# A change to a kernel

A Trainium2 kernel in raw Bass. Each change is traced through the code before it is run; then its result is given, and at the end why.

## The inputs

From the reference program:

~~~python
D_MODEL = 1024
BATCH = 1
SEQ = 256
DEPTH = 2
HEAD_DIM = 64
BLOCK = 128
LRU_WIDTH = D_MODEL // 2
LRU_BLOCKS = 8
LRU_BLOCK = LRU_WIDTH // LRU_BLOCKS
CONV_WIDTH = 4
LRU_C = 8.0
FOX_HEADS = (D_MODEL // 2) // HEAD_DIM
DIL_HEADS = (D_MODEL // 2) // HEAD_DIM
DIL_PATTERN = ((128, 1), (512, 4), (2048, 16))
SWA_Q_HEADS = (D_MODEL // 2) // HEAD_DIM
SWA_KV_HEADS = 2
SWA_WINDOW = 128
MEM_LEN = 256
XA_HEADS = 4
XA_HEAD_DIM = D_MODEL // XA_HEADS
D_FF = 4 * D_MODEL
ROPE_THETA = 10000.0
EPS = 1e-6
N_EVEN = (DEPTH + 1) // 2
N_ODD = DEPTH // 2
FOX_W = FOX_HEADS * HEAD_DIM
DIL_W = DIL_HEADS * HEAD_DIM
SWA_QW = SWA_Q_HEADS * HEAD_DIM
SWA_KW = SWA_KV_HEADS * HEAD_DIM
AB_IN = 2 * LRU_WIDTH + 3 * FOX_W + FOX_HEADS
AB_MIX = LRU_WIDTH + FOX_W
CD_IN = 3 * DIL_W + SWA_QW + 2 * SWA_KW
CD_MIX = DIL_W + SWA_QW
DEPTH_2 = 1
GRID_W = 64
N_Q_HEADS = 8
N_KV_HEADS = 2
ATTN_WIDTH = N_Q_HEADS * HEAD_DIM
KV_WIDTH = N_KV_HEADS * HEAD_DIM
Q_BLOCK = 128
DN_HEADS = 8
def setup_inputs(seed=0):
    out = dict(first_inputs(seed))
    for name, value in second_inputs(seed + 1).items():
        if name != "x":
            out[name + "_2"] = value
    return out
def setup_inputs(seed=0):
    import zlib
    import numpy as np
    out = dict(_drawn_inputs(seed))
    spreads = {}
    factors = {'lru_b_a': 8.0,
     'lru_b_i': 3.425,
     'cd_sink': 8.0,
     'xa_norm': 3.073,
     'b_ada_2': 5.005,
     'norm1_w_2': 3.358,
     'q_norm_w_2': 8.0,
     'k_norm_w_2': 8.0,
     'dn_norm_w_2': 7.719,
     'norm2_w_2': 3.332}
    for name, (base, spread) in spreads.items():
        noise = np.random.default_rng([zlib.crc32(name.encode()), seed]).standard_normal(out[name].shape)
        drawn = base * np.exp(spread * noise) if base else spread * noise
        out[name] = __import__('jax').numpy.asarray(drawn.astype(out[name].dtype))
    for name, factor in factors.items():
        out[name] = (out[name] * factor).astype(out[name].dtype)
    return out
~~~

## The kernel

This version passes the check below. Parts that the changes do not touch are left out, as marked.

~~~python
import itertools
import math
from contextlib import ExitStack
import numpy as np
import concourse.bass as bass
from concourse import mybir
F32 = mybir.dt.float32
ALU = mybir.AluOpType
ACT = mybir.ActivationFunctionType
AX = mybir.AxisListType
P = 128
S = 256
D = 1024
DC = D // P
# ... lines 15 to 18 left out
NE = 16
CAP = 2 * S // NE
# ... lines 21 to 25 left out
UNIT = DC * 512
NB = 32
COLS = {}
NCOL = 0
# ... lines 30 to 38 left out
NCON = 0
# ... lines 40 to 93 left out
def dense_units(a):
    ada_units = {}
    units = []
# ... lines 97 to 135 left out
def program(nc, a, out, plan):
    ctx = ExitStack()
    with ctx:
        def sb(name, n):
            return ctx.enter_context(nc.sbuf_tensor(name, [P, n], F32))
        def sem(name):
            return ctx.enter_context(nc.semaphore(name))
        ring = sb("ring", SLOTS * UNIT)
        xTt, hTt, side = sb("xT", DC * S), sb("hT", DC * S), sb("side", 2080)
        cols, cons, small_w = sb("cols", NCOL), sb("cons", NCON), sb("small_w", 64 + 256 + 128)
        arena, lru_w_, rtp = sb("arena", 13104), sb("lru_w", 1024), sb("root_pairs", 1024)
        more, rt, rs, sml = sb("more", 1280), sb("root", S), sb("rstd", S), sb("sml", 856)
        extra = sb("extra", UNIT)
        pb = ctx.enter_context(nc.psum_tensor("pb", [P, 8, 512], F32))
# ... lines 150 to 161 left out
        ident, ones, eps = con("ident"), con("ones"), con("eps")
# ... lines 163 to 166 left out
        xT, hT, memT = view(xTt, 0, DC, S), view(hTt, 0, DC, S), view(side, 0, DC, S)
# ... lines 168 to 214 left out
        hgT, yq, PGq = view(side, 512, 2, P), view(side, 1024, S), view(side, 1280, S)
# ... lines 216 to 223 left out
        csil, modc, g1s, g2s, wq8, hgt1 = small(8), small(48), small(8), small(8), small(1), small(8)
# ... lines 225 to 233 left out
        units = [(a["w_dense"][u], *size) for u, size in enumerate(plan[0])]
# ... lines 235 to 279 left out
        filled = [sem(f"bank_filled{i}") for i in range(8)]
# ... lines 281 to 283 left out
        x_in, mem_in, out_sent = sem("x_loaded"), sem("mem_loaded"), sem("out_sent")
# ... lines 285 to 319 left out
        fin_dve, fin_act = sem("result_chunks_vector"), sem("result_chunks_scalar")
        last_part = [sem(f"last_unit_part{i}_loaded") for i in range(4)]
# ... lines 322 to 330 left out
        marks = [0] * 8
# ... lines 332 to 336 left out
        for _s, _h in STAGES:
            FIRST_HEAD[_s] = sum(HEADS[s] for s in FIRST_HEAD)
        CAUSAL = {"fox": "m_fox", "dil": "m_dil", "swa": "m_swa"}
        FOX = [("fox", p) for p in range(4)]
        CD = [(stage, p) for stage in ("dil", "swa") for p in range(4)]
        WIDE = ("xa0", "xa1")
        FINISHED = (0, 1, 2, 3, 6, 7, 4, 5)
        HALF = (slice(0, 4), slice(4, 8))
# ... lines 345 to 350 stand in the diff
        SUMS_OF_UP = {1: ("s1", "s3", "s2", "s4")}
        def sum_count(layer, i, which):
            return 4 * (7 * layer + i - 1) + SUMS_OF_UP.get(i, ("s1", "s2", "s3", "s4")).index(which) + 1
        def weight_sums(layer, which, n):
            return 4 * (5 * layer + FIVE.index(which)) + n
# ... lines 356 to 367 left out
        def wide_sum(k):
            return wsum[2][:, k, :] if k < 3 else rs[:, :]
# ... lines 370 to 379 left out
        decays = ring[:, ASLOT * UNIT + 3584:ASLOT * UNIT + 4096]
# ... lines 381 to 384 left out
        def copied(eng, *names):
            for name in names:
                b, _, use = fillings[name]
                eng.wait_ge(freed[b], use)
# ... lines 389 to 398 left out
        def _(pe):
            at, bank, hs = [0], [0], [0]
            def fill(name, b=None):
                if b is None:
                    b = bank[0]
                    bank[0] = (b + 1) % 4
                if taken[b]:
                    pe.wait_ge(freed[b], taken[b])
                taken[b] += 1
                fillings[name] = (b, None, taken[b])
                return pb[:, b, :]
            def mark(ins, name, complete=True, u=None):
                b, _, use = fillings[name]
                marks[b] += 1
                ins.then_inc(filled[b], 1)
                if complete:
                    fillings[name] = (b, marks[b], use)
                if u is not None:
                    unit_read[u] = (b, marks[b])
            def take():
                while at[0] in ada_units:
                    at[0] += 1
                u = at[0]
                at[0] += 1
                if u in (NDENSE + ESLOT.index(R0), NDENSE + ESLOT.index(GSLOT)):
                    pe.wait_ge(halves_in, 32)
                if u < len(units) - 1:
                    pe.wait_ge(loaded[slot_of[u]], {SLOTS + 2: 32, SLOTS + 3: 48, SLOTS + 5: 96}.get(slot_of[u], 16) * nth[u])
                return slot_ap(u), u
            def mm(o, l, r, st, sp):
                return nc.tensor.matmul(o, l, r, start=st, stop=sp)
# ... lines 430 to 636 left out
            def grouped_attention(ready):
# ... lines 638 to 645 left out
                def turn(p):
                    for e in range(2):
# ... lines 648 to 650 left out
                        for kb in range(2):
                            for qb in range(2):
                                c = kb * S + qb * P
                                last = nc.tensor.transpose(ps[:, c:c + P], grouped(p, e)[0][:, qb, kb * P:(kb + 1) * P], ident)
# ... lines 655 to 666 left out
                for p in range(4):
# ... lines 668 to 670 left out
                    turn(p)
                    if p < 3:
                        scores(p + 1)
                    gates(n, 2, 4)
                    gates(n, 3, 4)
# ... lines 676 to 681 stand in the diff
                ps = fill(f"gu{e}", e % 2)
                for m in range(4):
                    if e == 0 and m == 1:
                        copied(pe, "xe00_second")
                    if m == 2 and between is not None:
# ... lines 687 to 692 stand in the diff
                        for q in range(4):
                            last = mm(ps[quad(q), :], xe[m // 2][:, 2 * (m % 2) + k, rows_:rows_ + CAP], w[k][:, 512 * q:512 * q + 512],
                                      m == 0 and k == 0, m == 3 and k == 1)
                    mark(last, f"gu{e}", m == 3, u)
            def turn_gates(e):
                pe.wait_ge(PG_ready, e + 1)
                ps = fill(f"pg{e}", 2)
                for t in range(TT):
                    last = nc.tensor.transpose(ps[:, t * P:(t + 1) * P], Pq[:, t * P:(t + 1) * P], ident)
                mark(last, f"pg{e}")
            def turn_hidden(e):
                pe.wait_ge(hg_ready, e + 1)
                ps = fill(f"ht{e}", 2)
                for c in range(2):
                    last = nc.tensor.transpose(ps[:, c * P:(c + 1) * P], hg[:, c * P:(c + 1) * P], ident)
                mark(last, f"ht{e}")
            def down(e):
                copied(pe, f"ht{e}")
                ps = fill(f"dn{e}", 3)
                for m in range(2):
                    w, u = take()
                    for i in range(4):
                        f = 4 * m + i
                        if u == NDENSE + ONCE:
# ... lines 717 to 724 stand in the diff
                                      f == 0, f == 7)
                    mark(last, f"dn{e}", m == 1, u)
            def combine(e):
                copied(pe, f"dn{e}", f"pg{e}")
# ... lines 729 to 748 stand in the diff
                u = at[0]
                at[0] += 1
                w = slot_ap(u)
                ps = [fill(f"ab_u{b}") for b in range(2)]
                for k in range(DC):
# ... lines 754 to 759 left out
                    for b in range(2):
                        for j in range(2):
                            last = nc.tensor.matmul(ps[b][:, j * S:(j + 1) * S], w[:, k, (2 * b + j) * P:(2 * b + j + 1) * P], raw_x[:, k, :],
                                                    start=k == 0 and j == 0, stop=k == DC - 1, skip_group_check=True)
# ... lines 764 to 768 left out
            for i in range(20):
                nc.tensor.matmul(pb[:, 3, 0:P], epsm, epsm, start=True, stop=True)
# ... lines 771 to 775 left out
            for k in range(DC):
                ready(k)
                last = mm(ps[0:8, 0:S], w_f[:, k, :], hT[:, k, :], k == 0, k == DC - 1)
            mark(last, "ab_f")
            columns("ab_gate", hT)
# ... lines 781 to 799 left out
            def cross_columns(layer, which, banks, middle=None):
# ... lines 801 to 810 left out
                for x in "1567423":
# ... lines 812 to 823 left out
                    for f in range(2):
                        for k in range(4):
# ... lines 826 to 828 left out
                            last = nc.tensor.matmul(ps[b][:, o:o + P], lhs[x][:, k, f * P:(f + 1) * P], rhs[x][:, k, :],
                                                    start=x in "156" and f == 0 and k == 0, stop=x not in "15" and k == 3,
                                                    skip_group_check=True)
# ... lines 832 to 881 left out
            def up_columns(layer, i, ready):
# ... lines 883 to 892 left out
                for x in "1567423":
# ... lines 894 to 905 left out
                    for f in range(2):
                        for k in range(4):
# ... lines 908 to 910 left out
                            last = nc.tensor.matmul(ps[b][:, o:o + P], lhs[x][:, k, f * P:(f + 1) * P], rhs[x][:, k, :],
                                                    start=x in "156" and f == 0 and k == 0, stop=x not in "15" and k == 3,
                                                    skip_group_check=True)
                    mark(last, name, True, u if x == "3" else None)
                    product_done["up", layer, i, x] = (banks[b], marks[banks[b]])
            def mlp(layer):
# ... lines 917 to 922 left out
                for i in range(8):
# ... lines 924 to 936 left out
                    for n in order:
# ... lines 938 to 944 left out
                        for k in range(4):
                            last = nc.tensor.matmul(pq[j[0]][:, FEAT[j[1]]], rows_[l](k), cols_[r](k),
                                                    start=g == 0 and k == 0 and n < 4, stop=g == 3 and k == 3,
                                                    skip_group_check=True)
# ... lines 949 to 961 left out
            def mixer_columns(which, banks, middle=None):
# ... lines 963 to 971 left out
                for x in "1567423":
# ... lines 973 to 984 left out
                    for f in range(2):
                        for k in range(4):
# ... lines 987 to 989 left out
                            last = nc.tensor.matmul(ps[b][:, o:o + P], lhs[x][:, k, f * P:(f + 1) * P], rhs[x][:, k, :],
                                                    start=x in "156" and f == 0 and k == 0, stop=x not in "15" and k == 3,
                                                    skip_group_check=True)
# ... lines 993 to 1382 left out
            for t in range(TT):
                last = nc.tensor.transpose(ps[0:NE, t * P:(t + 1) * P], aff[:, t, :], ident)
            mark(last, "affT")
            turn_row(1, 1)
            for q in range(4):
                fill(f"sum{q}", 4 + q)
# ... lines 1389 to 1391 left out
            for name, n, src in (("selM", 1, rw[3]), ("selT", 2, rw[2])):
                ps = fill(name)
                pe.wait_ge(sel_ready, n)
                for t in range(TT):
                    last = nc.tensor.transpose(ps[:, 16 * t:16 * t + 16], src[:, t * P:(t + 1) * P], ident[0:NE, 0:NE])
# ... lines 1397 to 1408 left out
                mark(last, "xe00_second" if g == i == 0 else f"xe{g}{i}")
            gather(0, 0, 3)
            for e in range(NE):
                gate_up(e, (lambda: gather(0, 1, 2)) if e == 0 else None)
                if e % EG == EG - 1 and e < NE - 1:
# ... lines 1414 to 1422 stand in the diff
            return pb[:, b, :], freed[b]
        def pairs(ps):
            return ps.rearrange("p (a b) -> p a b", a=2)
        def fours(ps):
            return ps.rearrange("p (a b) -> p a b", a=4)
        @block.sync
        def _(sp):
# ... lines 1430 to 1453 left out
            def load_quarters(places, at):
                for t, where, n in places:
                    sp.dma_start(t[:, where:where + n], units[NDENSE + TWICE][0][:, at:at + n]).then_inc(loaded[SLOTS + 5], 16)
                    at += n
            sp.dma_start(xT, a["xT"].rearrange("(c p) t -> p c t", p=P)).then_inc(x_in, 16)
            order = list(range(len(units)))
            order.insert(NDENSE + ESLOT.index(TSLOT), order.pop(NDENSE - 1))
            for u in order:
                w, nr, ncol = units[u]
                if u == 2:
                    sp.dma_start(lru_w_[:, :], a["lru_w"]).then_inc(lru_w_in, 16)
                    sp.dma_start(cons[:, EARLY:NCON], a["cons"][:, EARLY:NCON]).then_inc(late_in, 16)
# ... lines 1466 to 1472 left out
                if u == GATES_AT - 4:
                    sp.dma_start(extra[:, :], units[NDENSE][0]).then_inc(loaded[XSLOT], 16)
# ... lines 1475 to 1482 left out
                if u == NDENSE + ESLOT.index(SLOTS):
                    sp.wait_ge(dn_ready, 2)
                    load_quarters(QUARTERS[:4], 0)
                    sp.dma_start(cons[:, LAST:NCON], units[NDENSE + ESLOT.index(SLOTS + 2)][0][:, UNIT // 2:UNIT]).then_inc(loaded[SLOTS + 2], 16)
                    sp.dma_start(cons[:, DEAD:DEAD + 1024], units[NDENSE + ONCE][0][:, 0:1024]).then_inc(loaded[SLOTS + 3], 16)
                if u == NDENSE + ESLOT.index(LSLOT):
                    sp.wait_ge(mg_ready, 4)
                    sp.dma_start(half_unit(NDENSE + ESLOT.index(GSLOT), 1), units[NDENSE + ESLOT.index(GSLOT)][0][:, UNIT // 2:UNIT]).then_inc(halves_in, 16)
                if u == NDENSE + ESLOT.index(R0):
                    full(sp, "wo1_0")
                    sp.dma_start(half_unit(u, 0), w[:, 0:UNIT // 2]).then_inc(halves_in, 16)
                if before in ada_units:
                    sp.wait_ge(ada_ready, ada_units[before] + 1)
                elif before is not None:
                    b, m = unit_read[before]
                    sp.wait_ge(filled[b], m)
# ... lines 1499 to 1502 left out
                if u == NDENSE + ONCE:
                    full(sp, "h2_11")
                    load_quarters(QUARTERS[4:], sum(n for _, _, n in QUARTERS[:4]))
# ... lines 1506 to 1510 left out
                if u == NDENSE + ESLOT.index(SLOTS + 2):
                    sp.dma_start(arena[:, 8192:8192 + UNIT // 2], w[:, 0:UNIT // 2]).then_inc(loaded[SLOTS + 2], 16)
                    continue
                if u == NDENSE + ESLOT.index(R0):
                    sp.dma_start(half_unit(u, 1), w[:, UNIT // 2:UNIT]).then_inc(loaded[slot_of[u]], 16)
                    continue
                if u == NDENSE + ESLOT.index(GSLOT):
                    sp.dma_start(half_unit(u, 0), w[:, 0:UNIT // 2]).then_inc(loaded[slot_of[u]], 16)
                    continue
                if slot_of[u] == SLOTS + 2:
                    for i, half_ in enumerate(slot_ap(u)):
                        sp.dma_start(half_, w[:, i * UNIT // 2:(i + 1) * UNIT // 2]).then_inc(loaded[SLOTS + 2], 16)
# ... lines 1523 to 1525 left out
                if u == 0:
                    for i in range(4):
                        part = slice(i * UNIT // 4, (i + 1) * UNIT // 4)
                        sp.dma_start(t[:, at:at + UNIT][:, part], w[:, part]).then_inc(first_part[i] if i < 3 else loaded[slot_of[u]], 16)
                elif u < len(units) - 1:
                    sp.dma_start(t[:, at:at + n], w[:, 0:n]).then_inc(loaded[slot_of[u]], 16)
                else:
                    for i in range(4):
                        part = slice(i * UNIT // 4, (i + 1) * UNIT // 4)
                        sp.dma_start(t[:, at:at + UNIT][:, part], w[:, part]).then_inc(last_part[i], 16)
                if before in (up_unit[0, 0], up_unit[1, 0]):
                    full(sp, "norm_mlp0" if before == up_unit[0, 0] else "norm_mlp1")
# ... lines 1538 to 1548 stand in the diff
            pool.wait_ge(filled[b], done)
            pool.wait_ge(mn_ready, 9)
            for c in range(DC):
                nc.gpsimd.tensor_scalar(raw(c), memT[:, c, :], col("mem_norm1", c), None, ALU.mult).then_inc(mn_ready, 1)
            pool.wait_ge(pads, 2)
            nc.gpsimd.memset(s_R, 0.0).then_inc(one_ready, 1)
# ... lines 1555 to 1557 left out
            pool.wait_ge(filled[b], m)
# ... lines 1559 to 1587 left out
        def _(act):
            def fn(o, i, f, **kw):
                return nc.scalar.activation(o, i, f, **kw)
# ... lines 1591 to 1595 left out
            def copy(name, dst, src=lambda ps: ps, scale=1.0):
                ps, free = full(act, name)
                fn(dst, src(ps), ACT.Copy, scale=scale).then_inc(free, 1)
# ... lines 1599 to 1605 left out
            def pair_squares(tag, gain=None):
                for i in range(4):
                    copied(act, f"{tag}{i // 2}_{i % 2}")
                    if gain is not None:
                        fn(raw(2 * i + 1), xT[:, 2 * i + 1, :], ACT.Copy, scale=gain(2 * i + 1)).then_inc(raw_act, 1)
                    fn(sq[:, 2 * i:2 * i + 2, :], xT[:, 2 * i:2 * i + 2, :], ACT.Square).then_inc(norm_sq, 2)
            def root(tag):
                ps, free = full(act, f"norm_{tag}")
                fn(rt[:, :], ps[:, 0:S], ACT.Sqrt, scale=1.0 / D, bias=eps).then_inc(free, 1)
# ... lines 1615 to 1617 left out
            def shift(at):
                for c in range(DC):
                    shifted[0] += 1
                    act.wait_ge(hs_ready, shifted[0])
                    fn(hT[:, c, :], hT[:, c, :], ACT.Identity, bias=modc[:, at + c:at + c + 1]).then_inc(h_ready, 1)
# ... lines 1623 to 1625 left out
            def gates(n):
                ps, free = full(act, f"sg{n // 2}_{n % 2}")
                dst = (sga, sgd)[n // 4]
                fn(dst[:, 2 * (n % 4):2 * (n % 4) + 2, :], pairs(ps), ACT.Tanh, scale=0.5).then_inc(free, 1)
# ... lines 1630 to 1693 left out
            act.dma_start(cons[:, 0:EARLY], a["cons"][:, 0:EARLY]).then_inc(small_in, 16)
# ... lines 1695 to 1728 left out
            def mem_squares(i):
                if i in (1, 2):
                    act.wait_ge(mem_in, 16)
                    c = 4 * i - 4
                    fn(hT[:, c:c + 4, :], memT[:, c:c + 4, :], ACT.Square).then_inc(norm_sq, 4)
# ... lines 1734 to 1736 left out
            def first_block(layer, which):
                b, m = product_done["cross", layer, which, "1"]
                act.wait_ge(filled[b], m)
                fn(block_of(layer, which)[1], pairs(pb[:, b, :])[:, 0, :].rearrange("p (f t) -> p f t", f=2), ACT.Copy).then_inc(q1_copied, 1)
            def last_block(layer, which):
                b, _, use = fillings[f"x{which}{layer}_0"]
                act.wait_ge(out_ready, blocks_out_of(layer, which, 2))
                fn(block_of(layer, which)[0], pairs(pb[:, b, :])[:, 0, :].rearrange("p (f t) -> p f t", f=2), ACT.Copy).then_inc(freed[b], 1)
            def cross(layer, added):
# ... lines 1746 to 1753 left out
                for i in range(2):
                    b, m = product_done["value", layer, i, 0]
                    act.wait_ge(filled[b], m)
                    fn(vt[:, 0, 512 * i:512 * i + S], pb[:, b, 0:S], ACT.Copy).then_inc(vp_ready, 1)
# ... lines 1758 to 1761 left out
            def up_squares(layer, i):
                n = 7 * layer + i - 1
                fills = [fillings[f"up{layer}_{i}_{j}"] for j in range(3)]
                def product(x):
                    b, m = product_done["up", layer, i, x]
                    act.wait_ge(filled[b], m)
# ... lines 1768 to 1775 left out
                def square(z, f, t):
                    fn(hid[:, 4 * i + 2 * f:4 * i + 2 * f + 2, TOK[t]], pairs(z), ACT.Square).then_inc(hid_ready, 1)
                product("1")
                act.wait_ge(hid_ready, hid_count(layer, i - 1))
                fn(uz[0], pb[:, fills[0][0], FEAT[0]], ACT.Copy).then_inc(p1_copied, 1)
# ... lines 1781 to 1791 left out
            def mlp(layer):
                pair_squares(f"xo{layer}_", lambda c: col(f"mlp_norm{layer}", c))
                root(f"mlp{layer}")
                for n in range(2):
                    copied(act, f"up{layer}_0_{n}")
                    fn(hid[:, 2 * n:2 * n + 2, :], pairs(hrelu[:, n, :]), ACT.Square).then_inc(hid_ready, 1)
                for i in range(1, 8):
                    up_squares(layer, i)
                for i in range(2):
# ... lines 1801 to 1803 left out
                    act.wait_ge(filled[b], m)
                    ps = pb[:, b, :]
                    fn(quarters[0], ps[:, FEAT[0]], ACT.Copy).then_inc(q_copied, 1)
                    for c in FINISHED[4 * i:4 * i + 4]:
                        copied(act, f"dn{layer}_{c // 4}_{c % 4}")
                        if layer == 0:
                            fn(raw(c), xT[:, c, :], ACT.Copy, scale=col("cd_norm", c)).then_inc(raw_act, 1)
                            fn(sq[:, c, :], xT[:, c, :], ACT.Square).then_inc(norm_sq, 1)
                        else:
                            fn(sq[:, c, :], xT[:, c, :], ACT.Square)
                            fn(raw(c), xT[:, c, :], ACT.Square, scale=col("final_norm", c)).then_inc(norm_sq, 2)
# ... lines 1815 to 1817 left out
            def first_of_mixer(which, scale):
                b, m = product_done["mixer", which, "1"]
                act.wait_ge(filled[b], m)
                fn(mixer_block(which)[1], pb[:, b, FEAT[0]].rearrange("p (f t) -> p f t", f=2), ACT.Copy, scale=scale).then_inc(m1_copied, 1)
            def last_of_mixer(which, scale):
                b, _, use = fillings[f"cd_{which}0"]
                act.wait_ge(mout_ready, 2 * (MIXER.index(which) // 2) + 2)
                fn(mixer_block(which)[0], pb[:, b, FEAT[0]].rearrange("p (f t) -> p f t", f=2), ACT.Copy, scale=scale).then_inc(freed[b], 1)
            def swap_halves(r):
                for p in range(0, P, 32):
                    other = p + 32 if p % 64 == 0 else p - 32
                    fn(ROTATED[r][p:p + 32], zr[other:other + 32, 2 * r:2 * r + 2, :], ACT.Copy).then_inc(swapped, 1)
# ... lines 1830 to 1838 left out
            act.wait_ge(filled[b], m)
            fn(vt[:, 0, FEAT[0]], pb[:, b, FEAT[0]], ACT.Copy).then_inc(mv_copied, 1)
# ... lines 1841 to 1851 left out
            fn(rt[:, :], ps[:, 0:S], ACT.Sqrt, scale=1.0 / D, bias=eps2).then_inc(free, 1)
            ps, free = full(act, "norm_final")
            fn(raw(1), ps[:, 0:S], ACT.Sqrt, scale=1.0 / D, bias=eps).then_inc(free, 1)
# ... lines 1855 to 1922 left out
            for i in range(2):
                ps, _ = full(act, f"dz{i}")
                fn(dzt[:, 2 * i:2 * i + 2, :], pairs(ps), ACT.Tanh, scale=0.5).then_inc(dzt_ready, 1)
# ... lines 1926 to 1958 left out
            for c in range(DC):
# ... lines 1960 to 1962 left out
                fn(sq[:, c, :], xT[:, c, :], ACT.Square).then_inc(norm_sq, 1)
            copy("router_parts", rs[:, :], lambda ps: ps[:, 0:S])
            ps, _ = full(act, "router")
            fn(root_tok, ps[:, 32:34], ACT.Sqrt, scale=1.0 / D, bias=eps).then_inc(rt_root, 1)
# ... lines 1967 to 1974 left out
            def gathered(g, i):
                ps, free = full(act, f"xe{g}{i}")
                for c in range(4):
# ... lines 1978 to 1981 left out
                    ins = fn(xe[i][:, c, :], ps[:, c * P:(c + 1) * P], ACT.Identity, bias=modc[:, 24 + k:25 + k])
                ins.then_inc(free, 1)
            copy("gt2_rows", rs[:, :], lambda ps: ps[:, 0:S])
            gathered(0, 0)
            for e in range(NE):
                ps, _ = full(act, f"gu{e}")
                fn(tg, ps[:, 0:S], ACT.Tanh, scale=0.5).then_inc(eth_ready, 1)
                if e % EG == EG - 1 and e < NE - 1:
                    gathered(1 + e // EG, 0)
# ... lines 1991 to 1999 stand in the diff
            steps = [0]
            def link(ins):
                steps[0] += 1
                ins.then_inc(dve_step, 1)
                dve.wait_ge(dve_step, steps[0])
            def invert(tag):
                copied(dve, f"norm_{tag}")
                link(V.reciprocal(rs[:, :], rt[:, :]))
            def by_rstd(n):
                return rs[:, :].unsqueeze(1).broadcast_to([P, n, S])
            def norm(tag, gain, dst=None, signal=None):
                invert(tag)
                for c in range(DC):
                    V.scalar_tensor_tensor((hT if dst is None else dst)[:, c, :], xT[:, c, :], gain(c), rs[:, :],
                                           ALU.mult, ALU.mult).then_inc(h_ready if signal is None else signal, 1)
            def shifted_norm(tag, gain):
                invert(tag)
                for c in range(DC):
                    V.scalar_tensor_tensor(hT[:, c, :], xT[:, c, :], gain[:, c:c + 1], rs[:, :], ALU.mult, ALU.mult
                                           ).then_inc(hs_ready, 1)
            def add(tag, gain=None):
                for i in range(4):
                    name = f"{tag}{i // 2}_{i % 2}"
                    ps, free = full(dve, name)
                    V.tensor_tensor(xT[:, 2 * i:2 * i + 2, :], xT[:, 2 * i:2 * i + 2, :], pairs(ps), ALU.add).then_inc(free, 1)
                    if gain is not None:
                        copied(dve, name)
                        V.tensor_scalar(raw(2 * i), xT[:, 2 * i, :], gain(2 * i), None, ALU.mult).then_inc(raw_ready, 1)
# ... lines 2028 to 2074 left out
            def grouped_attention(between):
                h0 = FIRST_HEAD["gqa"]
                for p in range(4):
                    for e in range(2):
                        n = h0 + 2 * p + e
                        ps, free = full(dve, f"s{n}")
                        V.tensor_reduce(grouped(p, e)[1], pairs(ps), AX.X, ALU.max, negate=True).then_inc(mx_ready, 1)
# ... lines 2082 to 2090 left out
            def attention(stage, between=None):
                h0, heads = FIRST_HEAD[stage], HEADS[stage]
                def row_max(h):
                    n = h0 + h
                    ps, free = full(dve, f"s{n}")
                    V.tensor_reduce(nmx[:, n % 2, :], pairs(ps), AX.X, ALU.max, negate=True).then_inc(mx_ready, 1)
# ... lines 2097 to 2115 left out
            for c in range(DC):
                V.tensor_scalar(raw_x[:, c, :], xT[:, c, :], col("ab_norm", c), None, ALU.mult).then_inc(raw_x_ready, 1)
# ... lines 2118 to 2132 left out
            for i in range(2):
                ps, free = full(dve, f"ab_u{i}")
                dve.wait_ge(pads, 1)
                V.tensor_tensor(up[:, 2 * i:2 * i + 2, 3:3 + S], pairs(ps), by_rstd(2), ALU.mult).then_inc(free, 1)
# ... lines 2137 to 2176 left out
            def sum_memory():
# ... lines 2178 to 2180 left out
                V.tensor_tensor(hT[:, 0, :], hT[:, 0, :], hT[:, 1, :], ALU.add).then_inc(sum_ready, 1)
            paired(FOX, sum_memory)
            invert("mem")
            for c in range(DC):
                V.scalar_tensor_tensor(raw(c), memT[:, c, :], col("mem_norm0", c), rs[:, :], ALU.mult, ALU.mult).then_inc(mn_ready, 1)
# ... lines 2186 to 2231 left out
            def after_product(layer, which, x):
# ... lines 2233 to 2236 left out
                dve.wait_ge(filled[b], done)
# ... lines 2238 to 2297 left out
            def collect_values(layer, i):
# ... lines 2299 to 2302 left out
                for n in (4, 5, 6):
                    b, done = product_done["value", layer, i, n]
                    dve.wait_ge(filled[b], done)
# ... lines 2306 to 2329 left out
            def rectify(layer, n):
                ps, free = full(dve, f"up{layer}_0_{n}")
                V.scalar_tensor_tensor(pairs(hrelu[:, n, :]), pairs(ps), 0.0, by_rstd(2), ALU.max, ALU.mult).then_inc(free, 1)
            def up_product(layer, i, x):
                b, m = product_done["up", layer, i, x]
                dve.wait_ge(filled[b], m)
# ... lines 2336 to 2383 left out
            def mlp(layer):
# ... lines 2385 to 2421 left out
                for at, c in enumerate(FINISHED):
# ... lines 2423 to 2427 left out
                    V.tensor_tensor(xT[:, c, :], xT[:, c, :], ps[:, 0:S], ALU.add).then_inc(free, 1)
# ... lines 2429 to 2435 left out
                    V.tensor_scalar(raw_n1[:, c, 0:S], xT[:, c, :], gg[:, c:c + 1], None, ALU.mult).then_inc(raw_n1_ready, 1)
# ... lines 2437 to 2441 left out
            def prepare(layer, i):
# ... lines 2443 to 2445 left out
                def used(n):
                    if i:
                        b, m = product_done[layer, i - 1, n]
                        dve.wait_ge(filled[b], m)
                def combine(o, x, y, op, last=True):
                    ins = V.tensor_tensor(o, x, y, op)
                    if last:
                        ins.then_inc(ws_ready, 1)
# ... lines 2454 to 2474 left out
            def collect(layer, i):
                banks = [fillings[f"pq{layer}_{i}_{j}"][0] for j in range(4)]
                ps = [pb[:, b, :] for b in banks]
                def product(n):
                    b, m = product_done[layer, 4 * i + 3, n]
                    dve.wait_ge(filled[b], m)
# ... lines 2481 to 2510 left out
            def rotate(name, z, dst, cs, sn, ta, tb):
# ... lines 2512 to 2514 left out
                V.tensor_tensor(tb, pairs(ps), both(sn), ALU.mult).then_inc(free, 1)
# ... lines 2516 to 2520 left out
            def after_mixer(which, x):
                b, done = product_done["mixer", which, x]
                dve.wait_ge(filled[b], done)
# ... lines 2524 to 2647 left out
            for c in range(DC):
                V.scalar_tensor_tensor(hT[:, c, :], xT[:, c, :], gg[:, c:c + 1], rs[:, :], ALU.mult, ALU.mult).then_inc(hs_ready, 1)
# ... lines 2650 to 2652 left out
            for f in range(4):
                ps, _ = full(dve, f"dk{f}")
                V.tensor_copy(dk_shift[:, f:f + 1], ps[:, S:S + 1])
                V.tensor_tensor(cp[:, 4 + f, 2:2 + S], ps[:, 0:S], rs[:, :], ALU.mult).then_inc(dk_scaled, 1)
# ... lines 2657 to 2729 left out
            for r in (2, 3, 0, 1):
                ps, free = full(dve, f"l2{r}")
                z = cv[:, 2 * r:2 * r + 2, :]
                V.scalar_tensor_tensor(z, z, 0.0625 if r < 2 else 0.5, pairs(ps), ALU.mult, ALU.mult).then_inc(free, 1)
# ... lines 2734 to 2740 left out
            for r in range(3):
                ps, free = full(dve, f"qn{r}")
                z = PAIRS[r]
                V.scalar_tensor_tensor(z, z, wq8 if r < 2 else col("k_norm"), pairs(ps), ALU.mult, ALU.mult).then_inc(free, 1)
# ... lines 2745 to 2811 left out
            def open_gate(tag, b):
# ... lines 2813 to 2816 left out
                V.scalar_tensor_tensor(z, z, 1.0, pairs(ps), ALU.add, ALU.mult).then_inc(free, 1)
# ... lines 2818 to 2833 left out
            for r in range(2):
                ps, free = full(dve, f"on{r}")
                o = d_o[:, 2 * r:2 * r + 2, :]
                V.scalar_tensor_tensor(o, o, col("dn_norm"), pairs(ps), ALU.mult, ALU.mult).then_inc(free, 1)
# ... lines 2838 to 2846 left out
            for i, name in enumerate(("wo0_0", "wo0_1", "wo1_0", "wo1_1", "wo1_2")):
# ... lines 2848 to 2854 left out
                for c in two:
                    V.tensor_scalar(hT[:, c, :], xT[:, c, :], g2s[:, c:c + 1], None, ALU.mult).then_inc(h_ready, 1)
# ... lines 2857 to 2892 left out
            for e0, n in ((0, EG), (EG, NE - EG)):
                V.tensor_tensor(Ph[:, :, e0 * CAP:(e0 + n) * CAP].rearrange("p t (e r) -> p t e r", e=n),
                                con("slot").unsqueeze(1).unsqueeze(1).broadcast_to([P, TT, n, CAP]),
                                selc[:, :, e0:e0 + n].unsqueeze(3).broadcast_to([P, TT, n, CAP]), ALU.is_equal).then_inc(P_ready, 1)
            dve.wait_ge(P_ready, 2)
            def gated(e):
                V.tensor_tensor(Pq.rearrange("p (t q r) -> p t q r", t=TT, q=4),
                                Ph[:, :, e * CAP:(e + 1) * CAP].unsqueeze(2).broadcast_to([P, TT, 4, CAP]),
                                aff[:, :, e:e + 1].unsqueeze(3).broadcast_to([P, TT, 4, CAP]), ALU.mult).then_inc(PG_ready, 1)
            gated(0)
            ps, free = full(dve, "xe01")
            for c in range(4):
                ins = V.tensor_scalar(xe[1][:, c, :], ps[:, c * P:(c + 1) * P], modc[:, 28 + c:29 + c], None, ALU.add)
            ins.then_inc(free, 1)
            for e in range(NE):
                dve.wait_ge(eth_ready, e + 1)
                ps, free = full(dve, f"gu{e}")
# ... lines 2910 to 2912 left out
                                       ALU.mult, ALU.mult).then_inc(hg_ready, 1)
                dve.wait_ge(hg_ready, e + 1)
                V.nop().then_inc(free, 1)
                if e + 1 < NE:
                    full(dve, f"pg{e}")
# ... lines 2918 to 2928 stand in the diff
    a = {k: np.asarray(v) for k, v in inputs.items()}
    def as_cols(v):
        return v.reshape(-1, P).T
    def spread(v):
        return np.broadcast_to(v.reshape(1, -1), (P, v.size))
# ... lines 2934 to 2952 left out
    def as_chunks(w):
        return w.reshape(DC, P, -1).transpose(1, 0, 2).reshape(P, -1)
    def grouped(w):
        return np.concatenate([w[:, 0:64], w[:, 0:64], w[:, 64:128], w[:, 64:128], w[:, 128:256]], axis=1)
    arrays = {
        "xT": np.ascontiguousarray(a["x"][0].T), "memT": np.ascontiguousarray(a["mem"][0].T),
        "cols": np.ascontiguousarray(np.concatenate([packed[n] for n in COLS], axis=1)),
        "cons": constants(),
        "small_w": np.ascontiguousarray(np.concatenate([
            as_chunks(a["ab_w_in"][0][:, 2560:2568]), as_chunks(a["w_router_2"][0]),
            as_chunks(a["w_in_2"][0][:, 2816:2848])], axis=1)),
        "lru_w": lru_w.reshape(P, -1),
    }
# ... lines 2966 to 2973 stand in the diff
    weights["w_ada_T"] = a["w_ada_2"][0].T.reshape(-1, DC, P).transpose(0, 2, 1).reshape(-1, D)
    weights["cd_w_kv"] = grouped(a["cd_w_in"][0][:, 2048:2304])
    weights["w_kv_2"] = grouped(a["w_in_2"][0][:, 512:768])
    units, ada_units, gates_at = dense_units(weights)
    arrays["w_dense"] = np.zeros((len(units), P, UNIT), np.float32)
    for u, (w, r0, nr, c0, ncol) in enumerate(units):
        part = w[r0:r0 + nr, c0:c0 + ncol].reshape(nr // P, P, ncol).transpose(1, 0, 2)
        if u == len(units) - 1:
            part = part.reshape(P, DC, 2, S).transpose(0, 2, 1, 3)
        arrays["w_dense"][u, :, :nr // P * ncol] = part.reshape(P, -1)
    plan = ([(nr, ncol) for _, _, nr, _, ncol in units], ada_units, gates_at)
    nc = bacc.Bacc("TRN2", target_bir_lowering=False, num_devices=1, dynamic_dma_scratch_size=256)
    feeds = {f"in_{k}": np.ascontiguousarray(v) for k, v in arrays.items()}
    aps = {k: nc.dram_tensor(f"in_{k}", v.shape, F32, kind="ExternalInput").ap() for k, v in arrays.items()}
    out = nc.dram_tensor("out", (D, S), F32, kind="ExternalOutput").ap()
# ... lines 2989 to 2991 left out
~~~

## The check

Each version is built for the chip and then run in the instruction-level simulator with its race detector on. The run must end, and the outputs must be finite and agree with the reference within bounds. A version can fail by a data race, a semaphore race, a deadlock, NaN or inf, wrong values, a read of memory that it has not written, or a refusal by the build. The simulator fills memory that was never written with NaN and refuses most reads of bytes that still belong to an earlier tile.

## Change 1, to the kernel above

~~~diff
--- before.py
+++ after.py
@@ -345,6 +345,7 @@
         TOK = (slice(0, P), slice(P, S))
         FEAT = (slice(0, S), slice(S, 2 * S))
         product_done, down_unit, value_unit, up_unit = {}, {}, {}, {}
+        summed = {}
         cross_unit, mixer_unit = {}, {}
         MIXER = ("kc", "vc", "qd")
         FIVE, THREE = ("k", "v0", "v1", "q0", "q1"), ("k", "q0", "q1")
@@ -676,6 +677,10 @@
                     weigh(p)
             def quad(q):
                 return slice(CAP * q, CAP * q + CAP)
+            def keep_busy(n):
+                copied(pe, f"gu{NE - 2}")
+                for i in range(n):
+                    nc.tensor.matmul(pb[:, 0, :], ident, cons[:, 0:512], start=True, stop=True)
             def gate_up(e, between=None):
                 if e % EG == 0:
                     copied(pe, f"xe{e // EG}0")
@@ -687,6 +692,8 @@
                         between()
                     if m == 2 and e % EG == 0:
                         copied(pe, f"xe{e // EG}1")
+                    if e == NE - 1 and m:
+                        keep_busy(3)
                     w, u = take()
                     rows_ = CAP * (e % EG)
                     for k in range(2):
@@ -717,8 +724,6 @@
                             part = (w[0], w[1][:, 0:1024], w[1][:, 1024:2048], w[2])[i].rearrange("p (q n) -> p q n", q=4)
                         elif u != NDENSE + TWICE:
                             part = w[i // 2].rearrange("p (f q n) -> p f q n", f=2, q=4)[:, i % 2]
-                        if u == len(units) - 1:
-                            pe.wait_ge(last_part[i], 16)
                         for q in range(4):
                             piece = w[4 * i + q] if u == NDENSE + TWICE else part[:, q, :]
                             last = mm(ps[quad(q), 0:S], hgT[:, f % 2, (f // 2) * CAP:(f // 2 + 1) * CAP], piece,
@@ -729,20 +734,44 @@
                 for q in range(4):
                     for c in range(2):
                         last = nc.tensor.matmul(pb[:, 4 + q, c * S:(c + 1) * S], yq[quad(q), c * P:(c + 1) * P],
-                                                PGq[quad(q), :], start=False, stop=e == NE - 1, skip_group_check=True)
-                    if e == NE - 1:
-                        mark(last, f"sum{q}")
+                                                PGq[quad(q), :], start=False, stop=False, skip_group_check=True)
+            def combine_half(c):
+                copied(pe, f"last{c}", f"pg{NE - 1}")
+                if c:
+                    pe.wait_ge(fin_dve, 2)
+                    pe.wait_ge(fin_act, 2)
+                for q in range(4):
+                    ins = nc.tensor.matmul(pb[:, 4 + q, c * S:(c + 1) * S], yq[quad(q), c * P:(c + 1) * P], PGq[quad(q), :],
+                                           start=False, stop=True, skip_group_check=True)
+                    mark(ins, f"sum{q}")
+                    summed[q, c] = marks[4 + q]
+            def down_by_features(e):
+                copied(pe, f"ht{e}")
+                for c in range(2):
+                    w, u = take()
+                    ps = fill(f"last{c}", 3 if c == 0 else 0)
+                    for f in range(8):
+                        if c == 1 and f % 2 == 0:
+                            pe.wait_ge(last_part[f // 2], 16)
+                        part = w[f // 4].rearrange("p (f q n) -> p f q n", f=4, q=4)[:, f % 4]
+                        for q in range(4):
+                            ins = mm(ps[quad(q), 0:P], hgT[:, f % 2, (f // 2) * CAP:(f // 2 + 1) * CAP], part[:, q, :],
+                                     f == 0, f == 7)
+                        if c == 1 and f == 1:
+                            combine_half(0)
+                    mark(ins, f"last{c}", True, u)
+                combine_half(1)
             def begin_sums(quarters):
                 for q in quarters:
                     for c in range(2):
-                        last = nc.tensor.matmul(pb[:, 4 + q, c * S:(c + 1) * S], ident, xT[:, 2 * q + c, :], start=c == 0, stop=False,
+                        last = nc.tensor.matmul(pb[:, 4 + q, c * S:(c + 1) * S], ident, xT[:, 4 * c + q, :], start=c == 0, stop=False,
                                                 skip_group_check=True)
                 return last
             def gate_rows():
                 ps = fill("gt2_rows", 3)
                 for q in range(4):
                     for c in range(2):
-                        last = mm(ps[quad(q), c * P:(c + 1) * P], modc[:, 40 + 2 * q + c:41 + 2 * q + c].broadcast_to([P, CAP]), ident,
+                        last = mm(ps[quad(q), c * P:(c + 1) * P], modc[:, 40 + 4 * c + q:41 + 4 * c + q].broadcast_to([P, CAP]), ident,
                                   True, True)
                 mark(last, "gt2_rows")
             def first_unit():
@@ -1414,9 +1443,14 @@
                     gather(1 + e // EG, 0, 2)
                     gather(1 + e // EG, 1, (e + 1) % 2)
                 turn_gates(e)
+                if e == NE - 1:
+                    keep_busy(1)
                 turn_hidden(e)
-                down(e)
-                combine(e)
+                if e == NE - 1:
+                    down_by_features(e)
+                else:
+                    down(e)
+                    combine(e)
         def full(eng, name):
             b, m, _ = fillings[name]
             eng.wait_ge(filled[b], m)
@@ -1538,11 +1572,15 @@
                     sp.dma_start(c_row, c_d.rearrange("p k -> (p k)").unsqueeze(0).broadcast_to([P, D])).then_inc(c_row_in, 16)
                 if u == GATES_AT:
                     store_blocks()
+            rows_out = out.rearrange("(c p) t -> p c t", p=P)
+            sp.wait_ge(fin_dve, 2)
+            sp.wait_ge(fin_act, 2)
+            sp.dma_start(rows_out[:, 0:4, :], hT[:, 0:4, :]).then_inc(out_sent, 16)
             for i in range(2):
-                sp.wait_ge(fin_dve, i + 1)
-                sp.wait_ge(fin_act, i + 1)
-                sp.dma_start(out.rearrange("(c p) t -> p c t", p=P)[:, 4 * i:4 * i + 4, :], hT[:, 4 * i:4 * i + 4, :]).then_inc(out_sent, 16)
-            sp.wait_ge(out_sent, 32)
+                sp.wait_ge(fin_dve, 3 + i)
+                sp.wait_ge(fin_act, 3 + i)
+                sp.dma_start(rows_out[:, 4 + 2 * i:6 + 2 * i, :], hT[:, 4 + 2 * i:6 + 2 * i, :]).then_inc(out_sent, 16)
+            sp.wait_ge(out_sent, 48)
         @block.gpsimd
         def _(pool):
             b, done = product_done["mixer", "qd", "3"]
@@ -1991,9 +2029,10 @@
                     gathered(1 + e // EG, 1)
                 copy(f"pg{e}", PGq, lambda ps: ps[:, 0:S])
                 copy(f"ht{e}", hgT, lambda ps: ps[:, 0:S].rearrange("p (c n) -> p c n", c=2))
-            for i in (1, 3):
-                ps, _ = full(act, f"sum{i}")
-                fn(hT[:, 2 * i:2 * i + 2, :], pairs(ps), ACT.Copy).then_inc(fin_act, 1)
+            for c in range(2):
+                for q in (1, 3):
+                    act.wait_ge(filled[4 + q], summed[q, c])
+                    fn(hT[:, 4 * c + q, :], pb[:, 4 + q, c * S:(c + 1) * S], ACT.Copy).then_inc(fin_act, 1)
         @block.vector
         def _(dve):
             V = nc.vector
@@ -2918,11 +2957,15 @@
                     gated(e + 1)
                 if e == 0:
                     copied(dve, "gt2_rows")
-                ps, free = full(dve, f"dn{e}")
-                V.tensor_tensor(yq, ps[:, 0:S], rs[:, :], ALU.mult).then_inc(free, 1)
-            for i in (0, 2):
-                ps, _ = full(dve, f"sum{i}")
-                V.tensor_copy(hT[:, 2 * i:2 * i + 2, :], pairs(ps)).then_inc(fin_dve, 1)
+                if e < NE - 1:
+                    ps, free = full(dve, f"dn{e}")
+                    V.tensor_tensor(yq, ps[:, 0:S], rs[:, :], ALU.mult).then_inc(free, 1)
+            for c in range(2):
+                ps, free = full(dve, f"last{c}")
+                V.tensor_tensor(yq[:, c * P:(c + 1) * P], ps[:, 0:P], rs[:, c * P:(c + 1) * P], ALU.mult).then_inc(free, 1)
+                for q in (0, 2):
+                    dve.wait_ge(filled[4 + q], summed[q, c])
+                    V.tensor_copy(hT[:, 4 * c + q, :], pb[:, 4 + q, c * S:(c + 1) * S]).then_inc(fin_dve, 1)
 def kernel(**inputs):
     import concourse.bacc as bacc
     from concourse.bass_utils import run_bass_kernel_spmd
@@ -2966,8 +3009,9 @@
     up = np.stack([a["w_gate_2"][0], a["w_up_2"][0]], axis=1).reshape(NE, 2, 4, 2, P, 4, S)
     arrays["w_experts"] = np.concatenate([
         up.transpose(0, 2, 4, 3, 5, 1, 6).reshape(NE, 4, P, UNIT),
-        a["w_down_2"][0].reshape(NE, 2, 4, P, D).transpose(0, 1, 3, 2, 4).reshape(NE, 2, P, UNIT)],
+        a["w_down_2"][0].reshape(NE, 2, 4, P, 2, 4, P).transpose(0, 1, 3, 2, 5, 4, 6).reshape(NE, 2, P, UNIT)],
         axis=1).reshape(NE * 6, P, UNIT)
+    arrays["w_experts"][NE * 6 - 2:] = a["w_down_2"][0][NE - 1].reshape(DC, P, 2, 4, P).transpose(2, 1, 0, 3, 4).reshape(2, P, UNIT)
     weights = {name: a[name][0] for name in ("ab_w_in", "ab_w_out", "cd_w_in", "cd_w_out", "w_in_2",
                                              "w_attn_up_2", "w_dn_up_2", "w_o_2")}
     weights |= {name: a[name] for name in ("xa_w_q", "xa_w_kv", "xa_w_o", "mlp_w_up", "mlp_w_down")}
~~~

### Trace

1. Hunks in order.
 - `summed = {}` is a Python dict for semaphore targets.
 - `keep_busy(n)` adds matmuls of `ident` and `cons[:, 0:512]` into `pb[:, 0, :]`, behind `copied(pe, "gu14")`.
 - `gate_up` calls `keep_busy(3)` at e=15, m=1..3.
 - `down` loses its `last_part` waits.
 - `combine` loses its mark and stop. `combine_half` and `down_by_features` take over for expert 15, using banks 3, 0 and 4-7.
 - `begin_sums` and `gate_rows` change chunk 2q+c to 4c+q.
 - The expert loop calls the new functions at e=15.
 - SP sends the output in three DMAs (chunks 0-3, 4-5, 6-7) and waits for 48.
 - ACT and DVE evacuate in eight single-chunk copies. DVE multiplies `last0` and `last1` into halves of `yq`.
 - Host packing of `w_down_2` changes, with a special layout for the last two units.

2. Does the 4c+q renumbering agree everywhere? For ordinary experts the host splits D into (c:2, q:4, n:128). The transpose (0,1,3,2,5,4,6) gives NE, m, P, i, q, c, n. Piece q therefore has 256 columns, with half c holding chunk 4c+q. `gate_rows` puts `modc[:, 40+4c+q]` on rows quad(q), columns c*P. `begin_sums` seeds bank 4+q, half c with `xT[:, 4*c+q]`, and the outputs go to `hT[:, 4*c+q]`. Example: q=3, c=1 is chunk 7 in all four. The largest modc slice is 47:48 of 48. All agree, and the ONCE/TWICE pieces keep their 256-column blocks.

3. Last-unit layout: `reshape(DC, P, 2, 4, P).transpose(2, 1, 0, 3, 4)` gives c, P, f, q, n, that is 8*4*128 = 4096 = UNIT. PE reads `w[f // 4]` (2048 columns) as f=4, q=4, n=128. f=5 is half 1, index 1, and starts at column 2560 = 5*512. The hidden operand `hgT[:, f % 2, (f // 2)*CAP...]` is indexed as before with f=4m+i. The two assigned units are rows 94 and 95 of 96, expert 15's downs. The concatenate result is a fresh array, so the assignment is legal.

4. Are the weight waits kept? `take()` waits on `loaded` for unit 94 but not for the last unit. `last_part[i]` covers columns 1024i to 1024i+1023, which is f=2i and 2i+1. The new code waits at even f on `last_part[f // 2]`, so f=0,1 need part 0 and f=6,7 need part 3. The waits moved from `down` are all present.

5. Can `keep_busy` overwrite live data? Bank 0 last held gu14 (14 % 2 = 0), while gu15 is in bank 1. `freed[0]` for gu14 comes from DVE's `V.nop().then_inc(free, 1)` after `hg_ready` 15. The DVE read itself waits for `eth_ready` from ACT's tanh, so both readers are done. No gather follows e=14, because the `e < NE - 1` condition and e % EG exclude it when CAP*EG = 128 gives EG = 4. Its start flag clears bits only in bank 0, away from the open gu15 group. The next user of bank 0 is `last1`, on the same engine, and the Trainium skill's TensorE page says matmuls start and complete in program order.

6. Are `cons[:, 0:512]` bytes safe to read? The printed writers are the EARLY load, the late load, and weight loads into DEAD and LAST. DEAD and the unit positions are in omitted lines. PE takes ONCE and the SLOTS+2 units through `take`, which waits 48 and 32, each times `nth[u]`, on those semaphores. If those units precede expert 15's gate stage, the DMAs are ordered before the read. Whatever lies there is loaded, finite data, and the product is never evacuated: f=0 of `last1` starts afresh on every quadrant. A data question remains only if an overlay were still loading, and no printed line shows one.

7. `yq` hazards. The DVE write for `last0` follows filled[3] for last0, whose matmuls issue after combine(14) on PE, so the old reads are complete. The `last1` write goes to columns 128-255, while combine_half(0) reads columns 0-127. combine_half(0) waits freed[3] for `last0`, and combine_half(1) waits freed[0] for `last1`. `rs` is the gate rows, already awaited by `copied(dve, "gt2_rows")`. Bank 3's fill waits for dn14's free, which DVE still increments because 14 < NE - 1.

8. Bank conflict on 4-7? First half: PE writes bank 4+q, columns 0-255, and marks it; `summed[q,0]` records the count. DVE (q=0,2) and ACT (q=1,3) wait for that count and then read. PE's second half writes the same banks, columns 256-511. The Trainium skill's PSUM page says disjoint columns of one bank still collide. Before it stand `pe.wait_ge(fin_dve, 2)` and `pe.wait_ge(fin_act, 2)`. Each engine has exactly two c=0 copies, so all four reads have completed. Marks continue from `marks[4 + q]`, so `summed[q,1]` is one more. Second-half matmuls use start=False with bits already set by the seed, so they accumulate.

9. Deadlock trace. PE: last0, then last1 f=0,1, then wait for DVE's last0 product, four matmuls, then last1 f=2..7. DVE: last0 product, wait summed for q=0 and 2, then last1. Neither waits on a later step of the other. ACT finishes pg15 and ht15 before its sum waits, and PE needs ht15 earlier still. SP has issued the last parts before its output waits. The chain ends.

10. Does the early `hT[:, 0:4]` write touch something PE still reads? Unit 95 is still in use for f=2..7, but it lies in one contiguous `t[:, at:at + UNIT]` of 4096 columns, which the 2048-column hT cannot contain. Earlier PE users of hT precede the first mark in order. Output: the first DMA needs counts 2 and 2 (chunks 0,2 from DVE, 1,3 from ACT); 3 and 3 give chunks 4,5; 4 and 4 give 6,7. Three DMAs make 48.

11. `begin_sums` reads xT chunks in a new grouping; its call lines are omitted. The fills `sum{q}` come after affT, and affinities need the router over all eight chunks of xT, so every chunk is final. `modc` is also read over the same range 40-47 in one group.

12. Remaining legality: fp32 matmuls of N=512 fill one bank, quad starts are 0/32/64/96, and `fillings`/`summed` are filled while PE is traced, before ACT and DVE. The riskiest access is the second half's write into banks 4-7 beside the evacuation, closed by the two `fin` waits in combine_half. The forecast is that the version runs to the end with matching values; the residue is the unseen placement of the cons overlays.

Verdict before the run: it passes the check (chance of passing: 86 in 100).

### Result

The version passed the check. It also gave the right result on a Trainium2 chip.

## Why change 1 passed

A near version failed with a data race:

~~~text
PsumBankConflict: PSUM bank conflict (core 0): PE WRITE(pb) and the earlier Activation READ(pb) both use PSUM bank 5, partitions 0-31, and nothing orders them: the earlier instruction is Activation instruction #649 and engine PE is only synchronized with Activation instructions through #648.
Prior Instruction I-8403 : ACT Activation wait:S[bank_filled5]>=77 out=[dt.float32@hT_set+256:[[2048, 128], [1, 256]]] in=[dt.float32@pb_set+2560:[[4096, 128], [1, 256]], 0, 1, 0] func=ActivationFunctionType.Copy  update:S[result_chunks_scalar]++1
[cut]
~~~

From that version to this one:

~~~diff
--- before.py
+++ after.py
@@ -738,4 +738,7 @@
             def combine_half(c):
                 copied(pe, f"last{c}", f"pg{NE - 1}")
+                if c:
+                    pe.wait_ge(fin_dve, 2)
+                    pe.wait_ge(fin_act, 2)
                 for q in range(4):
                     ins = nc.tensor.matmul(pb[:, 4 + q, c * S:(c + 1) * S], yq[quad(q), c * P:(c + 1) * P], PGq[quad(q), :],
~~~

Change 1 splits the last expert by output halves, so each of banks 4 to 7 is evacuated twice. ACT and DVE copy columns 0-255 of `pb[:, 4 + q, ...]`, and PE then adds the c=1 half into columns 256-511 of the same bank. The columns are disjoint, but the Trainium skill's PSUM page says two engines collide on one bank and 32-partition quadrant whatever the address. Nothing in the data path orders PE behind ACT's copies: `copied(pe, f"last{c}", f"pg{NE - 1}")` waits for ACT's gate copy, which comes before them, and for DVE's product into `yq`, which at c=1 follows DVE's own two c=0 copies in its queue.

The line that orders PE behind ACT's copies is `pe.wait_ge(fin_act, 2)` under `if c:`; `pe.wait_ge(fin_dve, 2)` beside it states the same for DVE's copies. Each engine makes two c=0 copies, one increment each, so a count of 2 means all four reads are complete.

The near version lacks exactly these three lines. Its message pairs a PE write with ACT's read of bank 5, which waits `bank_filled5>=77`, reads 256 columns at `pb_set+2560` (5*512, the first half) and writes `hT_set+256`, chunk 1. That is the q=1, c=0 copy. Its `result_chunks_scalar` increment is the one PE did not await. In the kernel before change 1 each sum bank was marked only after both halves, so no final PE write followed a read.

The trace in hindsight. The forecast was right. Step 8 decided it: same bank, disjoint columns, closed by the two `fin` waits with two c=0 copies per engine. The near version's message names that same hazard. Step 6 rested on left-out lines for the overlays of `cons`, and step 11 on the omitted calls of `begin_sums`. Step 5 took EG = 4 from CAP*EG = 128, although EG's definition is not printed. The pass settles in the simulator that these reads were ordered and initialised, and the chip run gave the right result.

To carry over. When an accumulator bank is evacuated in two column halves while the matmul engine still writes the other half, check that the writer waits for every reader of that bank on each engine, since disjoint columns do not separate accesses.
